# A change to a kernel

A Trainium2 kernel in raw Bass. Each change is traced through the code before it is run; then its result is given, and at the end why.

## The inputs

From the reference program:

~~~python
D_MODEL = 1024
BATCH = 1
SEQ = 512
DEPTH = 1
DEC_BATCH = 8
DEC_SEQ = 1
PAST_LEN = 4096
PAGE_SIZE = 128
D_A = D_MODEL
D_B = D_MODEL
D_C = D_MODEL
K_A = 3
K_B = 31
CHUNK = 128
C_GROUPS = 8
C_HEAD = D_C // C_GROUPS
N_BRANCH = 3
SPLIT_WIDTHS = (D_A, D_A, D_A, D_B, D_B, D_C, D_C, N_BRANCH * D_MODEL)
D_IN_TOTAL = 3 * D_A + 2 * D_B + 2 * D_C + N_BRANCH * D_MODEL
N_EXPERTS = 16
N_EXPERT_GROUPS = 4
EXPERTS_PER_GROUP = N_EXPERTS // N_EXPERT_GROUPS
TOP_K = 2
D_EXPERT = D_MODEL // 2
ALPHA = (2 * DEPTH) ** 0.25
BETA = (8 * DEPTH) ** -0.25
LN_EPS = 1e-5
kernel_name = 'parallel_conv_chunkmlp_moe_decode_step'
_drawn_inputs = setup_inputs
def setup_inputs(seed: int = 0) -> dict:
    key = jax.random.key(seed)
    ks = iter(jax.random.split(key, 40))
    f32 = jnp.float32
    def nrm(shape, scale):
        return jax.random.normal(next(ks), shape, f32) * scale
    return {
        'x_prompt': nrm((BATCH, SEQ, D_MODEL), 1.0),
        'x_sample': nrm((DEC_BATCH, DEC_SEQ, D_MODEL), 1.0),
        'state_conv_a': nrm((DEPTH, DEC_BATCH, K_A - 1, D_A), 1.0),
        'state_conv_b': nrm((DEPTH, DEC_BATCH, K_B - 1, D_B), 1.0),
        'w_in': nrm((DEPTH, D_MODEL, D_IN_TOTAL), D_MODEL ** -0.5),
        'conv_a_w': nrm((DEPTH, K_A, D_A), K_A ** -0.5),
        'w_a_out': nrm((DEPTH, D_A, D_MODEL), BETA * D_A ** -0.5),
        'conv_b_w': nrm((DEPTH, K_B, D_B), K_B ** -0.5),
        'conv_b_bias': nrm((DEPTH, D_B), 0.02),
        'norm_b_g': 1.0 + nrm((DEPTH, D_B), 0.1),
        'norm_b_b': nrm((DEPTH, D_B), 0.02),
        'w_b_out': nrm((DEPTH, D_B, D_MODEL), BETA * D_B ** -0.5),
        'v_norm_g': 1.0 + nrm((DEPTH, D_C), 0.1),
        'v_norm_b': nrm((DEPTH, D_C), 0.02),
        'w_spatial': nrm((DEPTH, C_GROUPS, CHUNK, CHUNK), CHUNK ** -0.5),
        'b_spatial': 1.0 + nrm((DEPTH, C_GROUPS, CHUNK), 0.1),
        'w_c_out': nrm((DEPTH, D_C, D_MODEL), BETA * D_C ** -0.5),
        'w_o': nrm((DEPTH, D_MODEL, D_MODEL), BETA * D_MODEL ** -0.5),
        'ln1_g': 1.0 + nrm((DEPTH, D_MODEL), 0.1),
        'ln1_b': nrm((DEPTH, D_MODEL), 0.02),
        'router_w': nrm((D_MODEL, N_EXPERTS), D_MODEL ** -0.5),
        'router_b': nrm((N_EXPERTS,), 0.01),
        'expert_w_gate': nrm((DEPTH, N_EXPERTS, D_MODEL, D_EXPERT), D_MODEL ** -0.5),
        'expert_w_up': nrm((DEPTH, N_EXPERTS, D_MODEL, D_EXPERT), D_MODEL ** -0.5),
        'expert_w_down': nrm((DEPTH, N_EXPERTS, D_EXPERT, D_MODEL), BETA * D_EXPERT ** -0.5),
        'ln2_g': 1.0 + nrm((DEPTH, D_MODEL), 0.1),
        'ln2_b': nrm((DEPTH, D_MODEL), 0.02),
    }
def setup_inputs(seed=0):
    import zlib
    import numpy as np
    out = dict(_drawn_inputs(seed))
    spreads = {}
    factors = {'norm_b_b': 8.0, 'v_norm_b': 2.778, 'ln2_b': 2.816, 'conv_b_bias': 3.829}
    for name, (base, spread) in spreads.items():
        noise = np.random.default_rng([zlib.crc32(name.encode()), seed]).standard_normal(out[name].shape)
        drawn = base * np.exp(spread * noise) if base else spread * noise
        out[name] = __import__('jax').numpy.asarray(drawn.astype(out[name].dtype))
    for name, factor in factors.items():
        out[name] = (out[name] * factor).astype(out[name].dtype)
    return out
~~~

## The kernel

This version passes the check below. Parts that the changes do not touch are left out, as marked.

~~~python
# ... lines 1 to 4 stand in the diff
F32R = mybir.dt.float32r
BF16 = mybir.dt.bfloat16
I32 = mybir.dt.int32
ALU = mybir.AluOpType
ACT = mybir.ActivationFunctionType
AX = mybir.AxisListType
P = 128
D = 1024
KB = D // P
TP, TS = 512, 8
T = TP + TS
HALF = T // 2
NTB = 5
KA, KC = 3, 31
E, EF = 16, 512
FB = EF // P
GROUPS, PER_GROUP = 4, 4
CH = 4
# ... lines 23 to 30 left out
A_BG, A_CG, A_H, B_VAL, B_GATE, C_U, C_V, G_A, G_B, G_C = (D * i for i in range(10))
R_CONVB, R_CONVA, R_BIAS, R_NBG, R_NBB, R_VG, R_VB, R_L1G, R_L1B, R_STA = 0, 31, 34, 35, 36, 37, 38, 39, 40, 41
NROWS = R_STA + 2 * TS
N_S1 = 0
N_GA = N_S1 + 6 * KB
N_U = N_GA + 2 * KB
N_GC = N_U + KB
N_GB = N_GC + 2 * KB
N_WO = N_GB + 2 * KB
N_END = N_WO + KB
ROUNDS = [("rows", 1), ("sb0", 0), ("sb1", 1), ("ws0", 0), ("ws1", 1),
# ... lines 42 to 48 stand in the diff
BEFORE = {name: next((n for n, t in reversed(ROUNDS[:i]) if t == tile), None) for i, (name, tile) in enumerate(ROUNDS)}
class Tally:
    def __init__(self, eng, sem, start=0):
        self.eng, self.sem, self.base, self.n, self.var = eng, sem, start, 0, None
    def inc(self, ins):
        ins.then_inc(self.sem, 1)
# ... lines 55 to 58 left out
    def wait(self, lag=0):
        self.eng.wait_ge(self.sem, self.value(lag))
    def enter(self, i, per):
        self.outer, self.per, self.var, self.n0 = self.n, per, i * per, self.n
    def leave(self, count):
        assert self.n - self.n0 == self.per, (self.n - self.n0, self.per)
        self.var, self.n = None, self.n0 + self.per * count
def rep(ap, axis, n):
    v = ap.unsqueeze(axis)
    shape = list(v.shape)
    shape[axis] = n
    return v.to_broadcast(shape)
def build(nc, x_prompt, x_sample, state_conv_a, state_conv_b, w_in, conv_a_w, w_a_out, conv_b_w, conv_b_bias,
# ... lines 72 to 76 left out
    in_v = w_in[0].rearrange("(k p) n -> p k n", p=P)
    a_out_v = w_a_out[0].rearrange("(k p) n -> p k n", p=P)
    b_out_v = w_b_out[0].rearrange("(k p) n -> p k n", p=P)
    c_out_v = w_c_out[0].rearrange("(k p) n -> p k n", p=P)
    o_v = w_o[0].rearrange("(k p) n -> p k n", p=P)
# ... lines 82 to 84 left out
    with ExitStack() as ctx:
# ... lines 86 to 95 left out
        def place(name, where, shape, dt=F32, plus=0):
            return nc.alloc_sbuf_tensor_at(name, shape, dt, offset=at[where] + plus)
        def sb(name, shape, dt=F32):
            size = 1
            for n in shape[1:]:
                size *= n
            region(name, size * (2 if dt == BF16 else 4))
            return place(name, name, shape, dt)
        def sem(name):
            return ctx.enter_context(nc.semaphore(name))
        p_hi, p_lo = place("p_hi", "P_HI", [P, KB, T], F32R), place("p_lo", "P_LO", [P, KB, T], F32R)
        q_hi, q_lo = place("q_hi", "Q_HI", [P, KB, T], F32R), place("q_lo", "Q_LO", [P, KB, T], F32R)
        x_hi, x_lo = place("x_hi", "X_HI", [P, KB, T], F32R), place("x_lo", "X_LO", [P, KB, T], F32R)
        cb = place("cb", "CB", [P, KB, T])
        v = place("v", "V", [P, KB, T])
        m = place("m", "M", [P, KB, T])
# ... lines 112 to 118 stand in the diff
        w_lo = place("w_lo", "RING", [P, 2, KB, P], F32R, plus=4 * D * 4)
        x_tok = place("x_tok", "V", [P, 4, D])
        rows = place("rows", "M", [NROWS, D])
        xs_tok = place("xs_tok", "M", [TS, D], plus=D * 4)
# ... lines 123 to 138 left out
        ev = [sb(f"ev{i}", [P, T]) for i in range(5)]
# ... lines 140 to 147 left out
        ident = sb("ident", [P, P])
        mean_w = sb("mean_w", [P, P])
# ... lines 150 to 154 left out
        std = sb("std", [P, T])
        sums_b = acc_b
        sums = acc_a
        eps_t = sb("eps_t", [P, 2])
        rw = sb("rw", [P, KB, E])
        rb = sb("rb", [P, E])
# ... lines 161 to 163 left out
        probs, oh1, oh2, t1, t2, posm = (place(f"router{i}", "b_pad", [P, NTB, E], plus=i * NTB * E * 4) for i in range(6))
# ... lines 165 to 177 left out
        y_out = place("y_out", "b_pad", [C, D], plus=6 * NTB * E * 4)
        u = place("u", "ws_t", [C, EF], plus=2016)
        u_hi = place("u_hi", "ev4", [P, FB, C], F32R, plus=C * 4)
        u_lo = place("u_lo", "par", [P, FB, C], F32R)
# ... lines 182 to 187 stand in the diff
        pr = [ctx.enter_context(nc.psum_tensor(f"pr{i}", [P, 2, 512], F32)) for i in range(2)]
        work = [ctx.enter_context(nc.psum_tensor(f"work{i}", [P, 2, 512], F32)) for i in range(2)]
        xs_in, rows_in, states_in, spatial_in, late_in = (sem(n) for n in ("xs_in", "rows_in", "states_in", "spatial_in", "late_in"))
# ... lines 191 to 194 left out
        w_rounded = sem("w_rounded")
        w_split = sem("w_split")
        proj_done = sem("proj_done")
        evacuated = sem("evacuated")
        gated = sem("gated")
        round_done = sem("round_done")
# ... lines 201 to 207 stand in the diff
        v_ready = sem("v_ready")
        tails_ready = sem("tails_ready")
        tails_out = sem("tails_out")
        vt_ready = sem("vt_ready")
        a_split, b_split, c_split, merged_split = sem("a_split"), sem("b_split"), sem("c_split"), sem("merged_split")
        conv_done = sem("conv_done")
        b_normed, b_sig = sem("b_normed"), sem("b_sig")
        spatial_read = sem("spatial_read")
        h_ready = sem("h_ready")
        h_tok_ready = sem("h_tok_ready")
        h_stored = sem("h_stored")
        logits_ready, exp_ready = sem("logits_ready"), sem("exp_ready")
# ... lines 220 to 224 left out
        lg_turned, lg_ready = sem("lg_turned"), sem("lg_ready")
# ... lines 226 to 231 left out
        MATRICES = ("gate", "up", "down")
        class Pass:
            def __init__(self, tag):
# ... lines 235 to 237 left out
                self.landed = {k: [sem(tag + f"{k}_in{i}") for i in range(3)] for k in MATRICES}
                self.hi = {k: sem(tag + f"{k}_hi") for k in MATRICES}
                self.lo_dve = {k: sem(tag + f"{k}_lo_dve") for k in MATRICES}
                self.lo_pool = {k: sem(tag + f"{k}_lo_pool") for k in MATRICES}
                self.done = {k: sem(tag + f"{k}_done") for k in MATRICES}
                self.silu_ready, self.u_ready, self.y_ready = sem(tag + "silu"), sem(tag + "u"), sem(tag + "y_ready")
                self.u_turned, self.u_hi_ready, self.u_lo_ready = sem(tag + "u_turned"), sem(tag + "u_hi"), sem(tag + "u_lo")
                self.stored = sem(tag + "stored")
        first, further = Pass("first_"), Pass("more_")
# ... lines 247 to 254 stand in the diff
        def work_wait(eng, name):
            if BEFORE[name]:
                eng.wait_ge(*READ[BEFORE[name]])
# ... lines 258 to 268 left out
        def chunk(kind, slot, i, of=w_e):
            return of[kind][slot][:, i * CW:(i + 1) * CW]
        def rounded(kind, i, last=False):
            return ring[:, RING_AT["last" if last else kind][i]]
        def before_chunk(ps, kind, i, t, last=False):
# ... lines 274 to 281 left out
        def _(sp):
# ... lines 283 to 285 left out
            def load(slot, n, view, col):
                sp.wait_ge(w_split, n * 2 + 2)
                sp.sem_inc(loads_begun, 1)
                sp.dma_start(raw[:, slot], view[:, :, bass.ds(col, P)]).then_inc(raw_in[slot], 16)
# ... lines 290 to 302 left out
            def pairs(n0, gate, out_v):
                with sp.Fori(0, KB) as o:
                    load(0, o * 2 + n0, in_v, o * P + gate)
                    load(1, o * 2 + (n0 + 1), out_v, o * P)
            def singles(n0, view, col0):
                with sp.Fori(0, KB // 2) as i:
                    for s in range(2):
                        load(s, i * 2 + (n0 + s), view, i * 2 * P + (col0 + s * P))
            pairs(N_GA, G_A, a_out_v)
            singles(N_U, in_v, C_U)
# ... lines 313 to 319 stand in the diff
                sp.dma_start(w_e[kind][s][:].rearrange("p (k n) -> p k n", k=k), view[:, bass.ds(e * k, k), :]).then_inc(ps.landed[kind][s], 16)
            def reload(ps, s, e, kind, t):
                sp.wait_ge(ps.done[kind], t * CH + (2 * CH if kind == "down" else CH))
                expert_load(ps, s, e + 3, kind)
# ... lines 324 to 327 left out
                def step(e, m, third):
                    if m <= 12:
                        reload(ps, m % 3, e, "gate", e + n0)
                        reload(ps, m % 3, e, "up", e + n0)
                    if m:
                        if m <= 13:
                            reload(ps, (m - 1) % 3, e - 1, "down", e + n0 - 1)
                        store(ps, e - 1, e + n0 - 1, row0)
                each_tile(sp, step)
            def h_out():
                for b in range(NTB):
# ... lines 339 to 360 stand in the diff
            def load_back():
                sp.dma_start(h_back[:, 0:4, :], h_rows[0:TP, :].rearrange("(b p) n -> p b n", p=P)).then_inc(back_in, 16)
                sp.dma_start(h_back[0:TS, 4, :], h_rows[TP:T, :]).then_inc(back_in, 16)
# ... lines 364 to 366 left out
            with sp.If(n_max > C):
                store(first, E - 1, E - 1, 0)
                sp.wait_ge(first.stored, 16 * (E + 1))
# ... lines 370 to 394 left out
        def _(pool):
            chain = Tally(pool, pool_chain)
# ... lines 397 to 404 left out
            def lower(slot, n):
                for h in range(2):
                    k = slice(h * KB // 2, (h + 1) * KB // 2)
                    pool.wait_ge(w_rounded, n * 2 + (h + 1))
                    pool.tensor_tensor(w_lo[:, slot, k], raw[:, slot, k], w_hi[:, slot, k].bitcast(F32), ALU.subtract).then_inc(w_split, 1)
# ... lines 410 to 417 left out
            chain.wait()
            pool.affine_select(out=tri[:], in_=tri[:], compare_op=ALU.is_ge, fill=0.0, base=-1,
                               pattern=[[1, P]], channel_multiplier=-1)
            pool.iota(id_cols[:, :, 0], pattern=[[P, NTB]], base=0, channel_multiplier=0, allow_small_or_imprecise_dtypes=True)
            pool.iota(id_cols[:, :, 1], pattern=[[0, NTB]], base=0, channel_multiplier=1, allow_small_or_imprecise_dtypes=True)
# ... lines 423 to 432 stand in the diff
                pool.wait_ge(ps.ids_ready, t + 2)
                pool.wait_ge(ps.turned, t + 1)
# ... lines 435 to 437 left out
            def low_parts(ps, kind, s, t, last=False):
                for i in BY_POOL[kind]:
                    pool.wait_ge(ps.hi[kind], t * CH + (i + 1))
                    pool.tensor_tensor(chunk(kind, s, i, w_e_lo), chunk(kind, s, i), rounded(kind, i, last).bitcast(F32),
                                       ALU.subtract).then_inc(ps.lo_pool[kind], 1)
# ... lines 443 to 446 left out
                def step(e, m, third):
                    t = e + n0
                    if m == 0:
                        gather(ps, 1, t + 1)
                    low_parts(ps, "up", m % 3, t)
                    if m <= 13:
                        gather(ps, m, t + 2)
                    if m:
                        low_parts(ps, "down", (m - 1) % 3, t - 1)
                    if m < 15:
                        low_parts(ps, "gate", (m + 1) % 3, t + 1)
# ... lines 458 to 484 left out
        def _(act):
# ... lines 486 to 492 left out
            def evacuate(n, src, out, func=ACT.Copy):
                act.wait_ge(proj_done, n + 3)
                act.activation(out, src[:, :, 0:HALF], func).then_inc(evacuated, 1)
            def halves(ap):
                return ap.rearrange("p (h t) -> p h t", h=2)
# ... lines 498 to 503 left out
            def next_w(s, use, n):
                round_w(1 - s, use if s == 0 else use + 1, n + 1)
            def late_load(r):
# ... lines 507 to 510 left out
                if r == 3:
                    with nc.allow_non_contiguous_dma(reason="one weight per group"):
                        act.dma_start(w00[:].unsqueeze(2), w_spatial[0, :, 0, 0:1].partition_broadcast(P)).then_inc(spatial_in, 16)
                if r == 4:
                    act.dma_start(rw[:], router_w.rearrange("(k p) e -> p k e", p=P)).then_inc(late_in, 16)
                if r == 5:
                    act.dma_start(rb[:], router_b.partition_broadcast(P)).then_inc(late_in, 16)
            def column_block(j, with_loads=False):
                for r, (out, func, g) in enumerate(((halves(ev[0][:]), ACT.Sigmoid, 1), (halves(ev[1][:]), ACT.Copy, 1),
# ... lines 520 to 527 left out
                    else:
                        act.wait_ge(gated, j * 3 + g)
                    evacuate(n, pr[r % 2], out, func)
# ... lines 531 to 562 stand in the diff
                if k:
                    act.wait_ge(std_used, k)
                act.activation(halves(std[:]), work[TILE[name]][:, :, 0:HALF], ACT.Sqrt, bias=eps_t[:, 0:1]).then_inc(std_ready, 1)
            gate_pairs(N_GA, 0, 4)
# ... lines 567 to 570 left out
            for c in range(4):
                act.wait_ge(round_done, DONE[f"vt{c}"])
                act.activation(vt[:, c, :].rearrange("p (h t) -> p h t", h=2), work[TILE[f"vt{c}"]][:], ACT.Copy).then_inc(vt_ready, 1)
            for i, (name, k) in enumerate((("tailB", 38), ("tailA", 10), ("tailV", 8))):
                act.wait_ge(round_done, DONE[name])
                act.activation(tails[0:k, i, :].rearrange("p (h t) -> p h t", h=2), work[TILE[name]][0:k], ACT.Copy).then_inc(tails_ready, 1)
            act.wait_ge(tails_ready, 3)
            act.dma_start(new_b_prompt[0, 0], tails[0:30, 0, :]).then_inc(tails_out, 16)
            act.dma_start(new_b_sample[0, :, KC - 2, :], tails[30:38, 0, :]).then_inc(tails_out, 16)
            act.dma_start(new_a_prompt[0, 0], tails[0:2, 1, :]).then_inc(tails_out, 16)
            act.dma_start(new_a_sample[0, :, KA - 2, :], tails[2:10, 1, :]).then_inc(tails_out, 16)
# ... lines 582 to 612 stand in the diff
            def u_in(ps, t):
                act.wait_ge(ps.u_turned, t + 1)
                act.activation(u_hi[:].rearrange("p f t -> p (f t)"), pr[1][:, 0, 0:FB * C], ACT.Copy).then_inc(ps.u_hi_ready, 1)
            def rows_out(ps, t):
                act.wait_ge(ps.done["down"], t * CH + 2 * CH)
                act.wait_ge(ps.stored, t * 16 + 16)
                act.activation(y_out[:].rearrange("p (h n) -> p h n", h=2), work[1][0:C], ACT.Copy).then_inc(ps.y_ready, 1)
            def gate_silu(ps, t):
                act.wait_ge(ps.done["gate"], t * CH + CH)
                act.wait_ge(ps.u_ready, t + 1)
                act.activation(silu[:], pr[0][0:C, 0, :], ACT.Silu).then_inc(ps.silu_ready, 1)
            def expert_pass(ps, n0, uses):
                if ps is further:
                    act.wait_ge(ps.done["down"], n0 * CH + CH)
                    rounded_parts(ps, "gate", 0, uses[0], n0, free=range(CH))
                def step(e, m, i2):
                    t, s, last_s, next_s = e + n0, m % 3, (m - 1) % 3, (m + 1) % 3
                    if m == 0:
                        tokens_in(ps, 0, t)
                    rounded_parts(ps, "up", s, i2 + m // 3 + uses[s], t, free=() if m else (0, 1))
                    use = i2 + (m - 1) // 3 + uses[last_s]
                    if m:
                        rounded_parts(ps, "down", last_s, use, t - 1, chunks=(0, 1))
                    gate_silu(ps, t)
                    if m:
                        u_in(ps, t - 1)
                    if m < 15:
                        tokens_in(ps, m + 1, t + 1)
                    if m:
                        rounded_parts(ps, "down", last_s, use, t - 1, chunks=(2, 3))
                    if m < 15:
                        rounded_parts(ps, "gate", next_s, i2 + (m + 1) // 3 + uses[next_s], t + 1)
                    if m:
                        rows_out(ps, t - 1)
# ... lines 647 to 663 left out
            for b in range(NTB):
# ... lines 665 to 669 left out
                act.activation(fin[0:n, b, :], y_a[0:n, b, :], ACT.Identity, scale=agg[0:n, s, 2:3],
                               bias=agg[0:n, s, 3:4]).then_inc(normed, 1)
        @block.tensor
        def _(pe):
# ... lines 674 to 687 left out
            def setup_rows():
# ... lines 689 to 691 left out
                mm.then_inc(round_done, 1)
                pe.wait_ge(states_in, 16)
                for i in range(2):
                    work_wait(pe, f"sb{i}")
# ... lines 696 to 700 left out
                    mm.then_inc(round_done, 1)
            def setup_spatial():
                pe.wait_ge(spatial_masked, 1)
                pe.wait_ge(conv_done, KB)
                for i in range(2):
                    work_wait(pe, f"ws{i}")
# ... lines 707 to 714 stand in the diff
                    for w, x in ((w_hi, hi), (w_hi, lo), (w_lo, hi)):
                        for h in range(2):
                            mm = pe.matmul(pr[slot][:, h, 0:HALF], w[:, slot, k, :], x[:, k, h * HALF:(h + 1) * HALF],
                                           start=(k == 0 and w is w_hi and x is hi), stop=(k == KB - 1 and w is w_lo))
                mm.then_inc(proj_done, 1)
            def mean(name, z):
                work_wait(pe, name)
                for h in range(2):
                    mm = pe.matmul(work[TILE[name]][:, h, 0:HALF], mean_w[:], z[:, h * HALF:(h + 1) * HALF], start=True, stop=True)
                mm.then_inc(round_done, 1)
# ... lines 725 to 731 left out
            def pairs(n0, count, hi, lo, ready):
                with pe.Fori(0, count) as o:
                    project(0, o * 2 + n0, x_hi, x_lo)
                    pe.wait_ge(ready, KB)
                    project(1, o * 2 + (n0 + 1), hi, lo)
            def singles(n0, hi, lo):
                with pe.Fori(0, KB // 2) as i:
                    for s in range(2):
                        project(s, i * 2 + (n0 + s), hi, lo)
# ... lines 741 to 754 left out
            for c in range(4):
# ... lines 756 to 758 left out
                mm.then_inc(round_done, 1)
            for name, src in (("tailB", tail_b[:]), ("tailA", tail_a[:]), ("tailV", v[:, :, TP:T])):
                work_wait(pe, name)
# ... lines 762 to 764 left out
                mm.then_inc(round_done, 1)
            pe.wait_ge(vt_ready, 4)
            for q in range(4):
                work_wait(pe, f"sp{q}")
                for i in range(2):
                    g = 2 * q + i
                    for c in range(4):
                        mm = pe.matmul(work[TILE[f"sp{q}"]][:, i, c * P:(c + 1) * P], vt[:, c, g * P:(g + 1) * P], ws_t[:, g, :],
                                       start=True, stop=True)
                mm.then_inc(round_done, 1)
            singles(N_U, x_hi, x_lo)
# ... lines 776 to 804 stand in the diff
                for k in range(KB):
                    mm = pe.transpose(work[TILE[f"ht{b}"]][0:n, k // 4, k % 4 * P:(k % 4 + 1) * P], m[:, k, b * P:b * P + n], ident[:])
                mm.then_inc(round_done, 1)
            pe.wait_ge(mb_ready, 1)
            pe.wait_ge(const_ready, 3)
            work_wait(pe, "pos")
# ... lines 811 to 816 left out
            mm.then_inc(round_done, 1)
# ... lines 818 to 843 left out
            def down(ps, s, t, last=False):
# ... lines 845 to 856 left out
                def step(e, m, third):
                    t, s = e + n0, m % 3
                    x_hi_t, x_lo_t = hs_hi[:, m % 2], hs_lo[:, m % 2]
                    pe.wait_ge(ps.hs_lo_ready, t + 1)
                    pe.wait_ge(ps.silu_ready, t + 1)
                    product(ps, "gate", s, t, x_hi_t, x_lo_t, lambda h: pr[0][0:C, 0, :], 1)
                    if m <= 13:
                        find_ids(ps, t + 2)
                    if m:
                        turn_u(ps, t - 1)
                    if m < 15:
                        turn(ps, t + 1)
                    product(ps, "up", s, t, x_hi_t, x_lo_t, lambda h: pr[0][0:C, 1, :], 1)
                    if m:
                        down(ps, (m - 1) % 3, t - 1)
# ... lines 872 to 875 left out
            pe.sem_inc(first.done["down"], CH)
# ... lines 877 to 879 left out
            with pe.If(n_max > C):
                pe.sem_inc(further.turned, 1)
                pe.sem_inc(further.done["down"], CH)
                pe.wait_ge(first.y_ready, E + 1)
# ... lines 884 to 891 left out
        def _(dve):
            chain = Tally(dve, dve_chain)
            last = [chain]
            def do(ins, tally=chain):
                tally.inc(ins)
                last[0] = tally
            def settle():
                last[0].wait()
# ... lines 900 to 906 stand in the diff
            to_var, to_scale, to_fin = (Tally(dve, s) for s in (var_ready, scale_ready, fin_ready))
            def col(k, r):
                return par[:, bass.ds(k * NROWS + r, 1)]
            def blk(t, k, a=0, b=T):
# ... lines 911 to 922 left out
            dve.wait_ge(round_done, DONE["rows"])
# ... lines 924 to 930 left out
            par_k = par[:].rearrange("p (k r) -> p k r", r=NROWS)
# ... lines 932 to 977 left out
            looped = ((chain, 39), (gates, 3), (to(a_split), 1), (to(conv_done), 1))
# ... lines 979 to 984 left out
            def centre(name, z):
                dve.wait_ge(round_done, DONE[name])
                for h in range(2):
                    part = z[:, :, h * HALF:(h + 1) * HALF]
# ... lines 989 to 1005 left out
            def merge(n0, o, b, how):
                dve.wait_ge(evacuated, o * 2 + (n0 + 1 + 3))
                gate, prod = ev[2 * b], ev[2 * b + 1]
                if how == "first":
                    do(dve.tensor_tensor(blk(m, o), gate[:], prod[:], ALU.mult), gates)
                    return
                do(dve.tensor_tensor(gate[:], gate[:], prod[:], ALU.mult))
                settle()
                do(dve.tensor_tensor(blk(m, o), blk(m, o), gate[:], ALU.add), gates)
                if how == "last":
                    settle()
                    split(blk(m, o), blk(q_hi, o), blk(q_lo, o), to(merged_split))
                    settle()
# ... lines 1019 to 1024 stand in the diff
                do(dve.tensor_tensor(lo, z, hi.bitcast(F32), ALU.subtract), tally)
            merge(N_GA, 0, 0, "first")
            sum_blocks(v, sums)
            merge(N_GA, 1, 1, "first")
            merge(N_GA, 2, 0, "first")
            for i in range(2):
                dve.wait_ge(round_done, DONE[f"ws{i}"])
# ... lines 1032 to 1058 left out
            for i in range(KB):
# ... lines 1060 to 1063 left out
                gates.wait()
                split(v[:, i, :], q_hi[:, i, :], q_lo[:, i, :], to(c_split))
            settle()
            looped = ((chain, 6), (gates, 2), (to(b_split), 2))
            with dve.Fori(0, KB // 2) as i:
                for t, n in looped:
                    t.enter(i, n)
                for b in range(2):
# ... lines 1072 to 1074 left out
                    do(dve.tensor_tensor(blk(cb, o), blk(cb, o), blk(sig_b, o), ALU.mult))
                    settle()
                    split(blk(cb, o), blk(p_hi, o), blk(p_lo, o), to(b_split))
# ... lines 1078 to 1107 stand in the diff
            over_e = lambda t: rep(t[:], 2, E)
            def step(ins, tally=chain):
# ... lines 1110 to 1119 stand in the diff
            step(dve.tensor_reduce(s_sum[:], probs[:], AX.X, ALU.add))
            step(dve.reciprocal(s_sum[:], s_sum[:]))
            step(dve.tensor_tensor(probs[:], probs[:], over_e(s_sum), ALU.mult))
# ... lines 1123 to 1168 left out
            def tokens_low(ps, m, t):
                dve.wait_ge(ps.hs_hi_ready, t + 1)
                part = lambda x: x[:, m % 2].rearrange("p (h k) t -> p h (k t)", h=2)
# ... lines 1172 to 1285 left out
~~~

## The check

Each version is built for the chip and then run in the instruction-level simulator with its race detector on. The run must end, and the outputs must be finite and agree with the reference within bounds. A version can fail by a data race, a semaphore race, a deadlock, NaN or inf, wrong values, a read of memory that it has not written, or a refusal by the build. The simulator fills memory that was never written with NaN and refuses most reads of bytes that still belong to an earlier tile.

## Change 1, to the kernel above

~~~diff
--- before.py
+++ after.py
@@ -1,4 +1,4 @@
-from contextlib import ExitStack
+from contextlib import ExitStack, nullcontext
 import concourse.bass as bass
 from concourse import mybir
 F32 = mybir.dt.float32
@@ -42,7 +42,7 @@
           ("meanV", 0), ("varV", 0), ("meanB", 1), ("varB", 0),
           ("vt0", 1), ("vt1", 0), ("vt2", 1), ("vt3", 0), ("tailB", 1), ("tailA", 0), ("tailV", 1),
           ("sp0", 0), ("sp1", 1), ("sp2", 0), ("sp3", 1),
-          ("meanH", 0), ("varH", 1), ("logits", 0), ("ht0", 1), ("ht1", 0), ("ht2", 1), ("ht3", 0), ("ht4", 1),
+          ("meanX", 0), ("ht0", 1), ("ht1", 0), ("ht2", 1), ("ht3", 0), ("ht4", 1),
           ("pos", 0)]
 DONE = {name: i + 1 for i, (name, _) in enumerate(ROUNDS)}
 TILE = dict(ROUNDS)
@@ -112,7 +112,7 @@
         sig_b = place("sig_b", "V", [P, KB, T])
         vt = place("vt", "Q_HI", [P, 4, D])
         sq = place("sq", "Q_LO", [P, KB, T])
-        sq_h = place("sq_h", "RING", [P, KB, T])
+        wo = [place("wo0", "CB", [P, KB // 2, D]), place("wo1", "V", [P, KB // 2, D])]
         tails = place("tails", "Q_LO", [38, 3, D])
         raw = place("raw", "RING", [P, 2, KB, P])
         w_hi = place("w_hi", "RING", [P, 2, KB, P], F32R, plus=2 * D * 4)
@@ -182,6 +182,11 @@
         onehot = place("onehot", "acc_a", [P, NTB, C], BF16)
         iota = ev[4][:, 0:C]
         lg = ev[3]
+        diag = place("diag", "ev0", [P, NTB, P])
+        w_mean = sb("w_mean", [P, KB])
+        rw_b = sb("rw_b", [P, KB, E])
+        b_logit = sb("b_logit", [P, E])
+        r_tok = sb("r_tok", [P, NTB])
         stats = sb("stats", [P, 2, 2, 6])
         agg = sb("agg", [P, 2, 4])
         assert cursor[0] <= nc.sbuf_usable_end - 64, (cursor[0], nc.sbuf_usable_end)
@@ -201,7 +206,10 @@
         dve_chain = sem("dve_chain")
         setup_done = sem("setup_done")
         summed = sem("summed")
-        h_centred, h_white, sq_h_ready = sem("h_centred"), sem("h_white"), sem("sq_h_ready")
+        x_centred, z_ready, sq_ready, h_white = sem("x_centred"), sem("z_ready"), sem("sq_ready"), sem("h_white")
+        wo_in, wo_centred, rw_ready = sem("wo_in"), sem("wo_centred"), sem("rw_ready")
+        tok_var, tok_std, diag_ready, r_spread = sem("tok_var"), sem("tok_std"), sem("diag_ready"), sem("r_spread")
+        lg_transposed = sem("lg_transposed")
         centred = sem("centred")
         std_ready = sem("std_ready")
         std_used = sem("std_used")
@@ -247,8 +255,8 @@
         block = ctx.enter_context(nc.Block())
         READ = {"rows": (setup_done, 1), "sb0": (setup_done, 2), "sb1": (setup_done, 3),
                 "ws0": (setup_done, 4), "ws1": (setup_done, 5), "meanV": (centred, 1), "varV": (std_ready, 1),
-                "meanB": (centred, 2), "varB": (std_ready, 2), "meanH": (h_centred, KB), "varH": (std_ready, 3),
-                "tailB": (tails_ready, 1), "tailA": (tails_ready, 2), "tailV": (tails_ready, 3), "logits": (logits_ready, 1)}
+                "meanB": (centred, 2), "varB": (std_ready, 2), "meanX": (x_centred, KB),
+                "tailB": (tails_ready, 1), "tailA": (tails_ready, 2), "tailV": (tails_ready, 3)}
         READ.update({f"vt{c}": (vt_ready, c + 1) for c in range(4)})
         READ.update({f"sp{q}": (spatial_read, q + 1) for q in range(4)})
         READ.update({f"ht{b}": (h_tok_ready, b + 1) for b in range(NTB)})
@@ -313,7 +321,14 @@
             sp.dma_start(new_a_sample[0, :, 0:KA - 2, :], state_conv_a[0, :, 1:KA - 1, :]).then_inc(states_out, 16)
             sp.dma_start(new_b_sample[0, :, 0:KC - 2, :], state_conv_b[0, :, 1:KC - 1, :]).then_inc(states_out, 16)
             pairs(N_GC, G_C, c_out_v)
-            pairs(N_GB, G_B, b_out_v)
+            load(0, N_GB, in_v, G_B)
+            load(1, N_GB + 1, b_out_v, 0)
+            sp.wait_ge(b_split, KB)
+            for h in range(2):
+                sp.dma_start(wo[h][:], o_v[:, h * KB // 2:(h + 1) * KB // 2, :]).then_inc(wo_in, 16)
+            with sp.Fori(1, KB) as o:
+                load(0, o * 2 + N_GB, in_v, o * P + G_B)
+                load(1, o * 2 + (N_GB + 1), b_out_v, o * P)
             views = {"gate": (gate_v, KB), "up": (up_v, KB), "down": (down_v, FB)}
             def expert_load(ps, s, e, kind):
                 view, k = views[kind]
@@ -339,22 +354,18 @@
                     n = P if b < 4 else TS
                     sp.wait_ge(h_tok_ready, b + 1)
                     sp.dma_start(h_rows[b * P:b * P + n, :], h_tok[b][:]).then_inc(h_stored, 16)
-            early = [(e, kind) for e in (0, 1) for kind in MATRICES][:4]
-            for i in range(KB):
-                load(i % 2, N_WO + i, o_v, i * P)
-                if i % 2 and i // 2 < len(early):
-                    e, kind = early[i // 2]
-                    if i == 1:
-                        sp.wait_ge(proj_done, 2 + N_WO)
-                    if e == 1:
-                        sp.wait_ge(gated, 28 + 3 * KB + KB - 1)
-                    expert_load(first, e, e, kind)
+            sp.wait_ge(proj_done, 2 + N_WO)
+            expert_load(first, 0, 0, "gate")
+            expert_load(first, 0, 0, "up")
+            sp.wait_ge(z_ready, 1)
+            expert_load(first, 1, 1, "gate")
             expert_load(first, 1, 1, "up")
             sp.wait_ge(proj_done, 2 + N_END)
+            expert_load(first, 0, 0, "down")
             expert_load(first, 2, 2, "gate")
+            h_out()
             expert_load(first, 2, 2, "up")
             expert_load(first, 1, 1, "down")
-            h_out()
             expert_load(first, 2, 2, "down")
             sp.sem_inc(first.stored, 16)
             expert_pass(first, 0, 0)
@@ -423,10 +434,15 @@
             pool.iota(e_off[:], pattern=[[0, NTB], [C, E]], base=0, channel_multiplier=0, allow_small_or_imprecise_dtypes=True)
             pool.iota(c4[:].rearrange("p b (g i) -> p (b g) i", i=PER_GROUP), pattern=[[0, NTB * GROUPS], [-1, PER_GROUP]],
                       base=PER_GROUP, channel_multiplier=0, allow_small_or_imprecise_dtypes=True).then_inc(const_ready, 1)
-            with pool.Fori(0, (N_END - N_GA) // 2) as j:
+            with pool.Fori(0, (N_WO - N_GA) // 2) as j:
                 for s in range(2):
                     lower(s, j * 2 + (N_GA + s))
-            pool.wait_ge(gated, 28 + 4 * KB + KB - 1)
+            for i in range(KB):
+                for h in range(2):
+                    k = slice(h * KB // 2, (h + 1) * KB // 2)
+                    pool.wait_ge(w_rounded, (N_WO + i) * 2 + (h + 1))
+                    pool.tensor_tensor(w_lo[:, i % 2, k], wo[h][:, :, i * P:(i + 1) * P], w_hi[:, i % 2, k].bitcast(F32), ALU.subtract).then_inc(w_split, 1)
+            pool.wait_ge(z_ready, KB)
             pool.iota(iota, pattern=[[1, C]], base=0, channel_multiplier=0,
                       allow_small_or_imprecise_dtypes=True).then_inc(const_ready, 1)
             def gather(ps, m, t):
@@ -531,32 +547,37 @@
             column_block(0, with_loads=True)
             with act.Fori(1, KB) as j:
                 column_block(j)
-            def gate_pairs(n0, m0, count, with_b=False):
-                with act.Fori(0, count // 2) as i:
+            def round_wo(i):
+                act.wait_ge(proj_done, N_WO + i + 1)
+                for h in range(2):
+                    k = slice(h * KB // 2, (h + 1) * KB // 2)
+                    act.wait_ge(wo_centred, KB // 2 * (h + 1))
+                    act.activation(w_hi[:, i % 2, k], wo[h][:, :, i * P:(i + 1) * P], ACT.Copy).then_inc(w_rounded, 1)
+            def gate_pairs(n0, m0, count, with_b=False, last=False):
+                if last:
+                    gate_pairs(n0, m0, count - 2)
+                    n0, m0 = n0 + 2 * count - 4, m0 + count - 2
+                with (nullcontext(0) if last else act.Fori(0, count // 2)) as i:
                     for b in range(2):
                         mm = i * 2 + (m0 + b)
                         for s in range(2):
                             n = i * 4 + (n0 + 2 * b + s)
-                            next_w(s, i * 2 + (n0 // 2 + b), n)
+                            if last and b and s:
+                                round_wo(0)
+                            else:
+                                next_w(s, i * 2 + (n0 // 2 + b), n)
                             if s == 0:
                                 act.wait_ge(gated, mm + 26)
                             evacuate(n, pr[s], halves(ev[2 * b + s][:]), ACT.Copy if s else ACT.Sigmoid)
                         if with_b:
                             act.wait_ge(b_normed, i * 2 + (b + 1))
                             act.activation(sig_b[:, bass.ds(i * 2 + b, 1), :], cb[:, bass.ds(i * 2 + b, 1), :], ACT.Sigmoid).then_inc(b_sig, 1)
-            def singles(n0, m0, count, last=False):
-                with act.Fori(0, count // 2 - (1 if last else 0)) as i:
+            def singles(n0, m0, count):
+                with act.Fori(0, count // 2) as i:
                     for s in range(2):
                         n = i * 2 + (n0 + s)
                         next_w(s, i + n0 // 2, n)
                         act.wait_ge(gated, i * 2 + (m0 + s + 26))
-                        evacuate(n, pr[s], halves(ev[2 * s][:]))
-                if last:
-                    for s in range(2):
-                        n = n0 + count - 2 + s
-                        if s == 0:
-                            next_w(s, n // 2, n)
-                        act.wait_ge(gated, m0 + count - 2 + s + 26)
                         evacuate(n, pr[s], halves(ev[2 * s][:]))
             def root(name, k):
                 act.wait_ge(round_done, DONE[name])
@@ -582,31 +603,40 @@
             act.dma_start(new_v_sample[0, :, 0, :], tails[0:8, 2, :]).then_inc(tails_out, 16)
             singles(N_U, 8, 8)
             gate_pairs(N_GC, 16, 8, with_b=True)
-            gate_pairs(N_GB, 24, 8)
-            singles(N_WO, 32, 8, last=True)
+            gate_pairs(N_GB, 24, 8, last=True)
+            act.activation(r_tok[0:1, 0:1], eps_t[0:1, 0:1], ACT.Sqrt).then_inc(std_ready, 1)
+            for i in range(KB):
+                if i < KB - 1:
+                    round_wo(i + 1)
+                act.wait_ge(z_ready, i + 1)
+                act.activation(ev[i % 4][:], m[:, i, :], ACT.Square).then_inc(sq_ready, 1)
             def rounded_parts(ps, kind, s, use, t, free=(), last=False, chunks=range(CH)):
                 act.wait_ge(ps.landed[kind][s], use * 16 + 16)
                 for i in chunks:
                     if i not in free:
                         act.wait_ge(*before_chunk(ps, kind, i, t, last))
                     act.activation(rounded(kind, i, last), chunk(kind, s, i), ACT.Copy).then_inc(ps.hi[kind], 1)
-            for k in range(KB):
-                act.wait_ge(h_centred, k + 1)
-                act.activation(sq_h[:, k, :], m[:, k, :], ACT.Square).then_inc(sq_h_ready, 1)
-            root("varH", 2)
-            rounded_parts(first, "gate", 0, 0, 0, free=range(CH))
-            for k in range(KB):
+            act.wait_ge(tok_var, 1)
+            tok_sq = pr[1][:, 0, 0:2 * NTB].rearrange("p (b c) -> p b c", c=2)
+            act.activation(r_tok[:, 0:4].unsqueeze(2), tok_sq[:, 0:4, 0:1], ACT.Sqrt, bias=eps_t[:, 0:1]).then_inc(tok_std, 1)
+            act.activation(r_tok[0:TS, 4:5].unsqueeze(2), tok_sq[0:TS, 4:5, 0:1], ACT.Sqrt, bias=eps_t[0:TS, 0:1]).then_inc(tok_std, 1)
+            def h_affine(k):
                 act.wait_ge(h_white, k + 1)
                 act.activation(m[:, k, :], m[:, k, :], ACT.Identity, scale=par[:, k * NROWS + R_L1G:k * NROWS + R_L1G + 1],
                                bias=par[:, k * NROWS + R_L1B:k * NROWS + R_L1B + 1]).then_inc(h_ready, 1)
+            for k in range(2):
+                h_affine(k)
             act.wait_ge(lg_turned, 1)
-            act.activation(lg[0:E, :].rearrange("p (h t) -> p h t", h=2), work[TILE["logits"]][0:E, :, 0:HALF], ACT.Copy).then_inc(lg_ready, 1)
+            act.activation(lg[0:E, :].rearrange("p (h t) -> p h t", h=2), pr[0][0:E, :, 0:HALF], ACT.Copy).then_inc(lg_ready, 1)
+            for k in range(2, KB):
+                h_affine(k)
             act.wait_ge(logits_ready, 1)
             act.activation(probs[:], probs[:], ACT.Exp).then_inc(exp_ready, 1)
             for b in range(NTB):
                 n = P if b < 4 else TS
                 act.wait_ge(round_done, DONE[f"ht{b}"])
                 act.activation(h_tok[b][:].rearrange("p (h t) -> p h t", h=2), work[TILE[f"ht{b}"]][0:n], ACT.Copy).then_inc(h_tok_ready, 1)
+            rounded_parts(first, "gate", 0, 0, 0, free=range(CH))
             def tokens_in(ps, m, t):
                 act.wait_ge(ps.turned, t + 2)
                 act.activation(hs_hi[:, m % 2].rearrange("p (h k) t -> p h (k t)", h=2), work[0][:, :, 0:KB // 2 * C], ACT.Copy).then_inc(ps.hs_hi_ready, 1)
@@ -707,8 +737,9 @@
                     for g in range(4):
                         mm = pe.transpose(work[TILE[f"ws{i}"]][:, 0, g * P:(g + 1) * P], ws_nat[:, 4 * i + g, :], ident[:])
                     mm.then_inc(round_done, 1)
-            def project(slot, n, hi, lo):
-                pe.wait_ge(evacuated, n + 1)
+            def project(slot, n, hi, lo, wait_free=True):
+                if wait_free:
+                    pe.wait_ge(evacuated, n + 1)
                 for k in range(KB):
                     if k % (KB // 2) == 0:
                         pe.wait_ge(w_split, n * 2 + (5 + k // (KB // 2)))
@@ -776,29 +807,45 @@
             pairs(N_GC, KB, q_hi, q_lo, c_split)
             pairs(N_GB, KB, p_hi, p_lo, b_split)
             pe.wait_ge(merged_split, KB)
-            singles(N_WO, q_hi, q_lo)
-            pe.wait_ge(summed, 5)
-            mean("meanH", sums)
-            work_wait(pe, "varH")
+            for i in range(KB):
+                if i >= 2:
+                    pe.wait_ge(z_ready, i - 1)
+                project(i % 2, N_WO + i, q_hi, q_lo, wait_free=i < 2)
+                if i == 0:
+                    pe.wait_ge(summed, 5)
+                    mean("meanX", sums)
+            pe.wait_ge(rw_ready, 1)
+            pe.wait_ge(z_ready, KB - 1)
+            def logits(blocks):
+                for k in blocks:
+                    for h in range(2):
+                        mm = pe.matmul(pr[0][0:E, h, 0:HALF], rw[:, k, :], m[:, k, h * HALF:(h + 1) * HALF],
+                                       start=(k == 0), stop=(k == KB - 1))
+                return mm
+            logits((0, 1))
+            pe.wait_ge(summed, 6)
+            for b in range(NTB):
+                n = P if b < 4 else TS
+                mm = pe.matmul(pr[1][0:n, 0, 2 * b:2 * b + 2], sums[:, b * P:b * P + n], mean_w[:, 0:2], start=True, stop=True)
+            mm.then_inc(tok_var, 1)
+            logits((2, 3, 4))
+            pe.wait_ge(diag_ready, 1)
+            for b in range(NTB):
+                n = P if b < 4 else TS
+                for lo, hi in ((0, HALF - b * P), (HALF - b * P, n)) if b * P < HALF < b * P + n else ((0, n),):
+                    half, at_col = divmod(b * P + lo, HALF)
+                    mm = pe.matmul(pr[1][:, half, at_col:at_col + hi - lo], mean_w[0:n, :], diag[0:n, b, lo:hi], start=True, stop=True)
+            mm.then_inc(r_spread, 1)
+            mm = logits((5, 6, 7))
             for k in range(KB):
-                pe.wait_ge(sq_h_ready, k + 1)
-                for h in range(2):
-                    mm = pe.matmul(work[TILE["varH"]][:, h, 0:HALF], mean_w[:], sq_h[:, k, h * HALF:(h + 1) * HALF],
-                                   start=(k == 0), stop=(k == KB - 1))
-            mm.then_inc(round_done, 1)
-            pe.wait_ge(late_in, 32)
-            work_wait(pe, "logits")
-            for k in range(KB):
-                pe.wait_ge(h_ready, k + 1)
-                for h in range(2):
-                    mm = pe.matmul(work[TILE["logits"]][0:E, h, 0:HALF], rw[:, k, :], m[:, k, h * HALF:(h + 1) * HALF],
-                                   start=(k == 0), stop=(k == KB - 1))
+                mm = pe.matmul(pr[0][:, 1, 272:272 + E], mean_w[:], rw_b[:, k, :], start=(k == 0), stop=(k == KB - 1))
             mm.then_inc(lg_turned, 1)
             pe.wait_ge(lg_ready, 1)
             for b in range(NTB):
                 n = P if b < 4 else TS
-                mm = pe.transpose(work[TILE["logits"]][0:n, 0, b * E:(b + 1) * E], lg[0:E, b * P:b * P + n], ident[0:E, 0:E])
-            mm.then_inc(round_done, 1)
+                mm = pe.transpose(pr[0][0:n, 0, 272 + b * E:272 + (b + 1) * E], lg[0:E, b * P:b * P + n], ident[0:E, 0:E])
+            mm.then_inc(lg_transposed, 1)
+            pe.wait_ge(h_ready, KB)
             for b in range(NTB):
                 n = P if b < 4 else TS
                 work_wait(pe, f"ht{b}")
@@ -900,7 +947,7 @@
             gates = Tally(dve, gated, 3)
             dve.sem_inc(gated, 3)
             tallies = {s: Tally(dve, s) for s in (setup_done, x_split, a_split, b_split, c_split, merged_split, conv_done,
-                                                  b_normed, centred, summed, h_centred, h_white, std_used, v_ready, spatial_read)}
+                                                  b_normed, centred, summed, x_centred, z_ready, h_white, std_used, v_ready, spatial_read)}
             def to(s):
                 return tallies[s]
             to_logits, to_mb, to_count, to_slots = (Tally(dve, s) for s in (logits_ready, mb_ready, count_ready, slots_ready))
@@ -1019,6 +1066,10 @@
                     do(dve.tensor_scalar(blk(m, o), blk(x_hi, o).bitcast(F32), ALPHA, None, ALU.mult))
                     settle()
                     do(dve.scalar_tensor_tensor(blk(m, o), blk(x_lo, o).bitcast(F32), ALPHA, blk(m, o), ALU.mult, ALU.add))
+                    settle()
+                    do(dve.tensor_tensor(sums[:], m[:, 0, :] if o == 1 else sums[:], m[:, o, :], ALU.add) if o else
+                       dve.tensor_tensor(rw_b[:], rw[:], par_k[:, :, R_L1B:R_L1B + 1].to_broadcast([P, KB, E]), ALU.mult),
+                       to(summed) if o == KB - 1 else chain)
             def split(z, hi, lo, tally):
                 do(dve.tensor_copy(hi, z))
                 settle()
@@ -1078,30 +1129,54 @@
                     settle()
                 for t, _ in looped:
                     t.leave(KB // 2)
-            looped = ((chain, 8), (gates, 2), (to(merged_split), 2))
-            with dve.Fori(0, KB // 2) as i:
-                for t, n in looped:
-                    t.enter(i, n)
-                for b in range(2):
-                    merge(N_GB, i * 2 + b, b, "last")
-                    settle()
-                for t, _ in looped:
-                    t.leave(KB // 2)
-            for i in range(KB):
-                dve.wait_ge(evacuated, N_WO + i + 3)
-                do(dve.tensor_tensor(m[:, i, :], m[:, i, :], ev[2 * (i % 2)][:], ALU.add), gates)
-                if i:
-                    settle()
-                    do(dve.tensor_tensor(sums[:], m[:, 0, :] if i == 1 else sums[:], m[:, i, :], ALU.add), chain if i < KB - 1 else to(summed))
-            dve.wait_ge(round_done, DONE["meanH"])
+            def centre_weights(k):
+                part, col_k = wo[k // 4][:, k % 4, :], w_mean[:, k:k + 1]
+                do(dve.tensor_reduce(col_k, part, AX.X, ALU.add))
+                settle()
+                do(dve.tensor_scalar(col_k, col_k, 1.0 / D, None, ALU.mult))
+                settle()
+                dve.tensor_scalar(part, part, col_k, None, ALU.subtract).then_inc(wo_centred, 1)
+            dve.wait_ge(late_in, 32)
+            for o in range(KB):
+                merge(N_GB, o, o % 2, "last")
+                settle()
+                if 3 <= o < 7:
+                    dve.wait_ge(wo_in, 32)
+                    for k in (2 * o - 6, 2 * o - 5):
+                        centre_weights(k)
+            dve.tensor_tensor(rw[:], rw[:], par_k[:, :, R_L1G:R_L1G + 1].to_broadcast([P, KB, E]), ALU.mult).then_inc(rw_ready, 1)
+            dve.wait_ge(round_done, DONE["meanX"])
             for k in range(KB):
                 mk = m[:, k, :].rearrange("p (h t) -> p h t", h=2)
-                do(dve.tensor_tensor(mk, mk, work[TILE["meanH"]][:, :, 0:HALF], ALU.subtract), to(h_centred))
-            dve.wait_ge(std_ready, 3)
-            do(dve.reciprocal(std[:], std[:]))
+                do(dve.tensor_tensor(mk, mk, work[TILE["meanX"]][:, :, 0:HALF], ALU.subtract), to(x_centred))
+            for i in range(KB):
+                dve.wait_ge(proj_done, N_WO + i + 3)
+                to(x_centred).wait()
+                mi = m[:, i, :].rearrange("p (h t) -> p h t", h=2)
+                do(dve.tensor_tensor(mi, mi, pr[i % 2][:, :, 0:HALF], ALU.add), to(z_ready))
+                if i >= 2:
+                    dve.wait_ge(sq_ready, i)
+                    settle()
+                    do(dve.tensor_tensor(sums[:], ev[0][:] if i == 2 else sums[:], ev[(i - 1) % 4][:], ALU.add))
+            dve.wait_ge(sq_ready, KB)
             settle()
+            do(dve.tensor_tensor(sums[:], sums[:], ev[(KB - 1) % 4][:], ALU.add), to(summed))
+            dve.memset(r_tok[:], 1.0).then_inc(std_used, 1)
+            dve.wait_ge(tok_std, 2)
+            do(dve.reciprocal(r_tok[:, 0:4], r_tok[:, 0:4]))
+            do(dve.reciprocal(r_tok[0:TS, 4:5], r_tok[0:TS, 4:5]))
+            settle()
+            for b in range(NTB):
+                n = P if b < 4 else TS
+                ins = dve.tensor_scalar(diag[0:n, b, 0:n], ident[0:n, 0:n], r_tok[0:n, b:b + 1], float(D), ALU.mult, ALU.mult)
+                if b < NTB - 1:
+                    do(ins)
+                else:
+                    ins.then_inc(diag_ready, 1)
+            dve.wait_ge(r_spread, 1)
             for k in range(KB):
-                do(dve.tensor_tensor(m[:, k, :], m[:, k, :], std[:], ALU.mult), to(h_white))
+                mk = m[:, k, :].rearrange("p (h t) -> p h t", h=2)
+                do(dve.tensor_tensor(mk, mk, pr[1][:, :, 0:HALF], ALU.mult), to(h_white))
             grp = lambda t: t[:].rearrange("p b (g i) -> p (b g) i", i=PER_GROUP)
             flat = lambda t: t[:].rearrange("p b g -> p (b g)")
             over4 = lambda t: rep(flat(t), 2, PER_GROUP)
@@ -1110,10 +1185,13 @@
                 do(ins, tally)
                 settle()
             step(dve.memset(probs[:], 0.0))
-            dve.wait_ge(late_in, 32)
-            dve.wait_ge(round_done, DONE["logits"])
-            do(dve.tensor_tensor(probs[:, 0:4, :], work[0][:, 0, 0:4 * E].rearrange("p (b e) -> p b e", e=E), rep(rb[:], 1, 4), ALU.add))
-            step(dve.tensor_tensor(probs[0:TS, 4, :], work[0][0:TS, 0, 4 * E:5 * E], rb[0:TS, :], ALU.add))
+            dve.wait_ge(lg_turned, 1)
+            do(dve.scalar_tensor_tensor(b_logit[:], pr[0][:, 1, 272:272 + E], float(D), rb[:], ALU.mult, ALU.add))
+            dve.wait_ge(lg_transposed, 1)
+            lg_tok = pr[0][:, 0, 272:272 + NTB * E].rearrange("p (b e) -> p b e", e=E)
+            do(dve.tensor_tensor(probs[:, 0:4, :], lg_tok[:, 0:4, :], rep(r_tok[:, 0:4], 2, E), ALU.mult))
+            step(dve.tensor_tensor(probs[0:TS, 4, :], lg_tok[0:TS, 4, :], r_tok[0:TS, 4:5].to_broadcast([TS, E]), ALU.mult))
+            step(dve.tensor_tensor(probs[:], probs[:], rep(b_logit[:], 1, NTB), ALU.add))
             step(dve.tensor_reduce(s_max[:], probs[:], AX.X, ALU.max))
             step(dve.tensor_tensor(probs[:], probs[:], over_e(s_max), ALU.subtract), to_logits)
             dve.wait_ge(exp_ready, 1)
~~~

### Trace

1. The hunks, in order.
- Import `nullcontext`.
- ROUNDS drops meanH, varH and logits for `meanX` on tile 0.
- `sq_h` goes; `wo0` and `wo1` alias CB and V.
- New `diag` on ev0, plus `w_mean`, `rw_b`, `b_logit` and `r_tok`.
- New semaphores, and a new READ table.
- SP loads all of w_o in two DMAs after `b_split`, and the expert loads move.
- Pool takes the low parts of w_o from `wo`.
- ACT gains `round_wo`, squares into ev0 to ev3, per-token Sqrt and a split `h_affine`.
- PE keeps projections in `pr`, computes logits before normalisation, then variance, spread and bias.
- DVE centres w_o, adds straight from PSUM, builds `diag`, whitens `m` and corrects the logits.

2. Do the `wo` tiles fit, and are CB and V free? Each is 4*1024*4 = 16384 bytes in a region of 8*520*4 = 16640. SP waits `sp.wait_ge(b_split, KB)`. That increment sits on the last reader of `cb`, after the multiply that read `sig_b`. Free.

3. Can the w_o pipeline stall? `round_wo(0)` runs before `evacuate` of N_WO-1 and needs `wo_centred` 8. DVE centres k = 0,1 at o=3, 2,3 at o=4, 4,5 at o=5 and 6,7 at o=6. Merge 6 needs projections up to N_WO-3, already evacuated. `proj_done` N_WO+1 means projection N_WO-2 is done, so slot 0 is free. For i=1 the wait is N_WO+2, projection N_WO-1. For i=7 it is N_WO+8, projection N_WO+5, in the same slot. Pool waits `(N_WO + i) * 2 + (h + 1)` on `w_rounded`, following on from `lower`. It advances.

4. PSUM tiles during the w_o products. Project i waits `z_ready` i-1 from i=2 on, which is the add of i-2, the same `pr[i % 2]`. For i=7 it is 6, the add of block 5. `logits((0, 1))` waits `z_ready` 7, and block 6 was the last in `pr[0]`. These close.

5. Square buffers: ACT writes ev[0] again at i=4 after `z_ready` 5. DVE read ev[0] in the i=2 sum, and the `settle()` at i=3 waits for that sum before z 5 is issued. At i=7, ev[3] was read by the sum at i=4. `sums` is rewritten at i=2 only after DVE waited for meanX. Closed.

6. `diag` is 5*128*4 = 2560 bytes on a 2080-byte ev0, so it can run on into the following region, which in allocation order would be ev1. The squares in ev0 and ev1 were both consumed before `diag` is written, and `lg` is ev3. The spread splits at column 260: block 2 goes as (0,4) and (4,128), block 3 lands at half 1 column 124, and block 4 at 252 to 260. Each matmul uses start=True and nothing accumulates, so clearing bits costs nothing.

7. `r_tok` before the Sqrt. DVE issues `do(dve.tensor_tensor(sums[:], ...), to(summed))`, taking `summed` to 6, and only then `dve.memset(r_tok[:], 1.0).then_inc(std_used, 1)`. PE waits `summed` 6, then increments `tok_var`. ACT waits `tok_var` 1 and writes `r_tok[:, 0:4]`. Is the memset ordered before that write? The chain leaves DVE ahead of the memset. ACT waits on `std_used` only in `root`, and the remaining printed Sqrt path has no such wait. `act.wait_ge(tok_var, 1)` does not cover the memset. The two writes to the same bytes are unordered; a late memset would replace the deviations with 1.0.

8. `m` during whitening. PE runs `logits((2, 3, 4))`, then the spread with `mm.then_inc(r_spread, 1)`, then `logits((5, 6, 7))`, which reads m[:, 5..7]. DVE runs `dve.wait_ge(r_spread, 1)` and writes `mk` = m[:, k] in place for k = 0..7. For k = 0..4 the reads precede the spread matmul, and the Trainium skill states that matmuls start and complete in program order; closed. For k = 5 the PE read is issued after the increment that releases DVE. Does DVE wait for those reads anywhere? Its loop holds only `do(..., to(h_white))`; the `lg_turned` wait comes after the loop. So the read of m[:, 5] and its overwrite are unordered, as are 6 and 7. DVE does five blocks first, so timing may often favour PE, but no semaphore says so.

9. ACT's `h_affine` for k = 0,1 waits `h_white` and touches only blocks already read. The rest come after `lg_turned`, which follows all the logits. That part is ordered.

10. `pr[0]` after `lg_turned`. ACT copies `pr[0][0:E, :, 0:HALF]`, covering banks 0 and 1 on partitions 0 to 15. DVE, also released by `lg_turned`, reads `pr[0][:, 1, 272:272 + E]` for `b_logit`, the same second bank and first quadrant. Neither waits for the other: DVE's `lg_transposed` wait, which would follow ACT's copy, stands one line later. The Trainium skill says two engines reading one bank and quadrant at once collide, reads against reads included. This is another unordered pair.

11. Are the values otherwise sound? The mean of the w_o product is removed through the centred rows of w_o, and the mean of the ALPHA*x part through meanX. r multiplies the logits afterwards, and the bias term is D times mean_w applied to rw*L1B. The signs and factors agree if `mean_w` is 1/D, whose fill is left out. The expert loads' new places depend on left-out lines; gate1 now waits `z_ready` 1, which follows every x read on DVE.

12. Weighing: no hang or shape fault appears. Unordered pairs stand, among them the `r_tok` memset against ACT's Sqrt, whitening of m[:, 5..7] against the late logits, and two readers of `pr[0]`'s second bank. The `r_tok` pair is met first, while the `m` pair is the plainest and holds on every schedule as a missing order. A detector that follows semaphores should stop on one of them. The doubt is that the usual timing is benign. The forecast is a data race.

Verdict before the run: it fails with a data race (chance of passing: 17 in 100).

### Result

The version failed with a data race.

~~~text
RaceCondition: Single-core race (core 0)
WRITE(r_tok_166) without proper synchronization with prior op WRITE(r_tok_166) which is DVE instruction #586, but this WRITE is only synchronized with DVE instructions through #585.
Prior Instruction I-9493 : DVE Memset out=[dt.float32@r_tok_166_set:[[5, 128], [1, 5]]] mode=Const constant=1065353216  update:S[std_used]++1
Current Instruction I-2310 : ACT Activation wait:S[tok_var]>=1 out=[dt.float32@r_tok_166_set:[[5, 128], [1, 4]]] in=[dt.float32@pr1_set:[[1024, 128], [2, 4]], dt.float32@eps_t_118_set:[[2, 128], [1, 1]], 1, 0] func=ActivationFunctionType.Sqrt  update:S[tok_std]++1
~~~

## Trying a fix

Step 7 found it: `Memset` #586 on `std_used` follows #585, whose `summed` count leads to `tok_var` and the ACT Sqrt. The memset must precede that count, yet follow `sq_ready`. The same missing order in steps 8 and 10 is mended with `lg_turned` and `lg_transposed` waits.

~~~diff
--- before.py
+++ after.py
@@ -1160,7 +1160,7 @@
                     do(dve.tensor_tensor(sums[:], ev[0][:] if i == 2 else sums[:], ev[(i - 1) % 4][:], ALU.add))
             dve.wait_ge(sq_ready, KB)
+            dve.memset(r_tok[:], 1.0).then_inc(std_used, 1)
             settle()
             do(dve.tensor_tensor(sums[:], sums[:], ev[(KB - 1) % 4][:], ALU.add), to(summed))
-            dve.memset(r_tok[:], 1.0).then_inc(std_used, 1)
             dve.wait_ge(tok_std, 2)
             do(dve.reciprocal(r_tok[:, 0:4], r_tok[:, 0:4]))
@@ -1176,4 +1176,6 @@
             dve.wait_ge(r_spread, 1)
             for k in range(KB):
+                if k == 5:
+                    dve.wait_ge(lg_turned, 1)
                 mk = m[:, k, :].rearrange("p (h t) -> p h t", h=2)
                 do(dve.tensor_tensor(mk, mk, pr[1][:, :, 0:HALF], ALU.mult), to(h_white))
@@ -1186,7 +1188,6 @@
                 settle()
             step(dve.memset(probs[:], 0.0))
-            dve.wait_ge(lg_turned, 1)
+            dve.wait_ge(lg_transposed, 1)
             do(dve.scalar_tensor_tensor(b_logit[:], pr[0][:, 1, 272:272 + E], float(D), rb[:], ALU.mult, ALU.add))
-            dve.wait_ge(lg_transposed, 1)
             lg_tok = pr[0][:, 0, 272:272 + NTB * E].rearrange("p (b e) -> p b e", e=E)
             do(dve.tensor_tensor(probs[:, 0:4, :], lg_tok[:, 0:4, :], rep(r_tok[:, 0:4], 2, E), ALU.mult))
~~~

The `summed` increment now follows the memset, and `sq_ready` still orders the memset after ACT's first write of `r_tok`. PE reaches `lg_turned` without any `h_white` count, and ACT reaches `lg_ready` after two blocks, so neither wait should deadlock. No count or space changes. The remaining risk is a hidden fault in the moved expert loads, the early rounding or aliases whose lines are left out. Chance of passing: 77 in 100.

The patched version passed the check.

The pass confirms that the reported `r_tok` race is gone and that the added waits do not deadlock; the version was not run on a chip. The patch cures the fault. At `k == 5` the `lg_turned` wait also covers the `rw_b` matmuls, and `b_logit` gives up its overlap with ACT's copy and PE's transposes. No run tested those two hunks alone. The forecast's remaining risk rested on left-out lines.

## Why change 1 failed

The rule is the message's: a write must be synchronised with another engine's earlier write of those bytes. Before the change `r_tok` did not exist. The whitening overwrote `m` before the logits read it, and DVE read the logits' tile only after the transposes, which followed ACT's copy.

On a chip the engines are ordered only by semaphores, so a memset landing late would leave 1.0 in place of the deviations. The hazard is real, though PE's work in between makes it improbable; not run.

The trace in hindsight. Step 7 decided it, with the pair that the message names. One detail of step 5 is false: at i=3 the last `do` went to `z_ready`, so that `settle()` waits for the add of block 3, which DVE issues after the sum, and not for the sum's own increment; the patched version keeps those lines and passed, so its conclusion stands. Steps 8 and 10 named two further pairs, and the patched version orders both. No run shows either fault, since the message stops at `r_tok`. Step 6 guessed that ev1 follows ev0, and step 11 left the fill of `mean_w` and the moved expert loads to unprinted lines; the pass, which keeps these lines, is consistent with them.

To carry over. When a buffer is initialised by one engine's compute instruction and then written by another engine, check that the semaphore chain the second engine awaits starts at the initialising instruction or at a later compute instruction or drain of its engine, not at the one just before it. When a normalisation is moved past a matmul, check that every in-place block write waits for that matmul's reads.
